# A change to a kernel

A Trainium2 kernel in raw Bass. Each change is traced through the code before it is run; then its result is given, and at the end why.

## The inputs

From the reference program:

~~~python
D_MODEL = 1024
BATCH = 1
SEQ = 512
DEPTH = 2
HEAD_DIM = 64
N_GROUP_HEADS = 4
GROUP_WIDTH = N_GROUP_HEADS * HEAD_DIM
MIX_WIDTH = 4 * GROUP_WIDTH
MLA_Q_RANK = 256
MLA_KV_RANK = 128
MLA_NOPE = 64
MLA_ROPE = 32
MLA_V = 64
SWA_KV_HEADS = 2
SWA_WINDOW = 128
IDX_HEADS = 8
IDX_DIM = 32
DSA_TOPK = 256
FOX_HEADS = 4
D_FF = 4 * D_MODEL
ROPE_THETA = 10000.0
Q_BLOCK = 128
EPS = 1e-6
IN_SPLITS = (
    MLA_Q_RANK, MLA_KV_RANK, MLA_ROPE,
    GROUP_WIDTH, SWA_KV_HEADS * HEAD_DIM, SWA_KV_HEADS * HEAD_DIM,
    GROUP_WIDTH, GROUP_WIDTH, GROUP_WIDTH, IDX_HEADS * IDX_DIM, IDX_DIM, IDX_HEADS,
    GROUP_WIDTH, GROUP_WIDTH, GROUP_WIDTH, FOX_HEADS,
)
IN_WIDTH = sum(IN_SPLITS)
DEPTH_2 = 1
HEADS_PER_GROUP = 8
ATTN_GROUPS = ((128, 1), (512, 4), (2048, 16))
N_GROUPS = len(ATTN_GROUPS)
N_ATTN_HEADS = N_GROUPS * HEADS_PER_GROUP
ATTN_WIDTH = HEADS_PER_GROUP * HEAD_DIM
QKV_WIDTH = N_GROUPS * 3 * ATTN_WIDTH
BLOCK = 128
POOL_WINDOWS = (2, 4, 8, 16)
def setup_inputs(seed=0):
    out = dict(first_inputs(seed))
    for name, value in second_inputs(seed + 1).items():
        if name != "x":
            out[name + "_2"] = value
    return out
def setup_inputs(seed=0):
    import zlib
    import numpy as np
    out = dict(_drawn_inputs(seed))
    spreads = {}
    factors = {'mla_q_norm': 8.0,
     'mla_kv_norm': 6.039,
     'swa_sinks': 8.0,
     'fox_b_f': 2.867,
     'norm_g_2': 3.683,
     'b_ada_2': 8.0,
     'pool_scale_2': 3.308}
    for name, (base, spread) in spreads.items():
        noise = np.random.default_rng([zlib.crc32(name.encode()), seed]).standard_normal(out[name].shape)
        drawn = base * np.exp(spread * noise) if base else spread * noise
        out[name] = __import__('jax').numpy.asarray(drawn.astype(out[name].dtype))
    for name, factor in factors.items():
        out[name] = (out[name] * factor).astype(out[name].dtype)
    return out
~~~

## The kernel

This version passes the check below. Parts that the changes do not touch are left out, as marked.

~~~python
from contextlib import ExitStack
import itertools
import math
import numpy as np
import concourse.bass as bass
from concourse import mybir
F32 = mybir.dt.float32
F32R = mybir.dt.float32r
BF16 = mybir.dt.bfloat16
ALU = mybir.AluOpType
ACT = mybir.ActivationFunctionType
AX = mybir.AxisListType
P = 128
# ... lines 14 to 57 left out
GOES_TO = ((0, 1, None), (0, 1, P_A11), (0, 0, None), (1, 0, None), (1, 0, P_S1), (0, 0, P_S2), (1, 1, None))
# ... lines 59 to 122 left out
SIDE = ([("L",)] + [("U", t) for t in range(TT)] + [("K",)]
# ... lines 124 to 174 left out
    before = np.where(j > i, 0.0, NEG)
# ... lines 176 to 260 left out
    orders, roles = [list(range(RAW_SLOTS))], []
# ... lines 262 to 290 left out
    def add(key, slot, parts=1):
# ... lines 292 to 325 left out
def build(nc, A, out):
    ctx = ExitStack()
    with ctx:
        def sem(name):
            return ctx.enter_context(nc.semaphore(name))
# ... lines 331 to 341 left out
        ones, ident = masks[:, 3 * P:4 * P], masks[:, 4 * P:5 * P]
# ... lines 343 to 483 left out
        G = ctx.enter_context(nc.psum_tensor("G", [P, 4, 512], F32))
        S = ctx.enter_context(nc.psum_tensor("S", [P, 4, 512], F32))
# ... lines 486 to 515 left out
        act_high = {a: sem(f"{a.lower()}_high_ready") for a, _ in PRODUCTS}
        act_low = {a: sem(f"{a.lower()}_low_ready") for a, _ in PRODUCTS}
        squared, bank_summed, sum_taken, half_spent = (
            sem(n) for n in ("squared", "bank_summed", "sum_taken", "half_spent"))
        dve_step = sem("dve_step")
# ... lines 521 to 526 left out
        mod_filled, mod_taken, scaled_ready = sem("mod_filled"), sem("mod_taken"), sem("scaled_ready")
# ... lines 528 to 662 left out
        def second_scalar(act, last_piece):
# ... lines 664 to 689 left out
            def exponentials2(g, i):
                it = item_base(g) + i
                _, m, tile0, tiles, blocks = ITEMS2[g][i]
# ... lines 693 to 723 left out
            def host2(job):
                dst = far if job == Z_JOB else qkv[:, 4 * block_of(job):4 * block_of(job) + 4]
                for pos in range(32):
                    if pos == 15:
                        ahead(job, 0)
                    if pos >= 16 and pos % 4 == 3:
# ... lines 730 to 733 left out
                        to, bank = dst[:, t, :], G[:, t, :]
# ... lines 735 to 738 left out
                    for _ in range(HOSTED2[job].get(pos, 0)):
# ... lines 740 to 750 left out
            for n in range(4):
# ... lines 752 to 754 left out
                for t in range(TT):
                    act.wait_ge(bank_filled, unit2(GATE_JOBS + n) + t + 1)
                    act.activation(gates[n][:, t, :], G[:, t, :], ACT.Sigmoid).then_inc(bank_drained, 1)
# ... lines 758 to 776 left out
        def second_vector(dve, step, root, normal_rows):
# ... lines 778 to 810 left out
            for t in range(TT):
                normal_half(t, 0)
                if t == TT - 1:
                    for n in range(2):
                        at = slice(512 * n, 512 * n + 512)
                        ins = dve.tensor_tensor(gate_row[:, at], G[:, 2 + n, :], gate_row[:, at], ALU.add)
                    ins.then_inc(mod_taken, 1)
                if t == 1:
                    dve.wait_ge(mod_filled, 2)
                    step.done(dve.tensor_tensor(mod[:], G[:, 1, 0:2 * KT], mod_b[:], ALU.add))
# ... lines 821 to 830 left out
            def row_maxima(g, i):
                it = item_base(g) + i
                _, m, tile0, tiles, blocks = ITEMS2[g][i]
# ... lines 834 to 857 left out
            def take_output(g, i):
                it = item_base(g) + i
                _, m, tile0, tiles, _ = ITEMS2[g][i]
# ... lines 861 to 916 left out
            step.done(ins)
            for t in range(TT):
                ins = dve.tensor_tensor(sum_a[:, t, ov], sum_a[:, t, ov], sig_z[:, t, :], ALU.mult)
            ins.then_inc(z_rows_ready, 1)
            for t in range(TT):
                ins = dve.tensor_tensor(zp_rows[:, t, :], zp_rows[:, t, :], sig_zp[:, t, :], ALU.mult)
            step.done(ins)
            step.done(dve.memset(win[:, :, 0:PAD], 0.0))
            for g, w in enumerate(POOL_WINDOWS):
                u = u_rows[:, g, :]
                step.done(dve.tensor_copy(win[:, 0, PAD:], u))
                at = 0
                for n in range(g + 1):
                    step.done(dve.tensor_tensor(win[:, 1 + n % 2, PAD:], win[:, at, PAD:],
                                                win[:, at, PAD - 2 ** n:PAD + SEQ - 2 ** n], ALU.add))
                    at = 1 + n % 2
                step.done(dve.scalar_tensor_tensor(u, win[:, at, PAD:], 1.0 / w, win[:, 0, PAD:], ALU.mult, ALU.subtract))
                step.done(dve.tensor_tensor(win[:, at, PAD:2 * PAD], win[:, at, PAD:2 * PAD], inv_count[:, g, :], ALU.mult))
                ins = dve.tensor_tensor(u[:, 0:PAD], win[:, at, PAD:2 * PAD], win[:, 0, PAD:2 * PAD], ALU.subtract)
                ins.then_inc(pooled_ready, 1)
                dve.wait_ge(pooled_ready, g + 1)
            for k in range(4):
                dve.wait_ge(tr_filled, TR2_Z + k + 1)
                two_parts(at_hi[:, k, :], at_lo[:, k, :], S[:, k, :]).then_inc(tr_drained, 1)
            for g in range(4):
                dve.wait_ge(small_filled, SM2_POOL + g + 1)
                full = win[:, g % 2, PAD:]
                dve.scalar_tensor_tensor(full, S[:, g % 2, :], pool_gain[:, g:g + 1], zp_rows[:, g, :], ALU.mult,
                                         ALU.mult).then_inc(small_drained, 1)
                dve.wait_ge(small_drained, SM2_POOL + g + 1 + PAIR_CREDIT)
                step.done(two_parts(pt_hi[:, g, :], pt_lo[:, g, :], full))
            dve.engine_nop().then_inc(split_ready, 1)
            dve.wait_ge(bank_drained, unit2(BRANCH) + UNITS_CREDIT)
            for e in range(2):
                for t in range(TT):
                    a = gates[e][:, t, :]
                    dve.wait_ge(bank_filled, unit2(BRANCH + e) + t + 1)
                    dve.tensor_tensor(a, a, G[:, t, :], ALU.mult).then_inc(bank_drained, 1)
                for t in range(TT):
                    a, b = gates[e][:, t, :], gates[2 + e][:, t, :]
                    dve.wait_ge(bank_filled, unit2(BRANCH + e) + TT + t + 1)
                    dve.tensor_tensor(b, b, G[:, t, :], ALU.mult).then_inc(bank_drained, 1)
                    dve.wait_ge(bank_drained, unit2(BRANCH + e) + TT + t + 1 + UNITS_CREDIT)
                    step.done(dve.tensor_tensor(a, a, b, ALU.add))
                    two_parts(h_hi[:, 4 * e + t, :], h_lo[:, 4 * e + t, :], a).then_inc(split_ready, 1)
            gate_weights()
            dve.wait_ge(gain2_loaded, 16)
            step.done(dve.tensor_scalar(gain_row[:], gain_row[:], -0.5, None, ALU.mult))
            for j in range(2):
                at = slice(512 * j, 512 * j + 512)
                for t in range(TT):
                    dve.wait_ge(bank_filled, unit2(OUT2 + j) + t + 1)
                    if not j:
                        tmp = win[:, t % 2, PAD:]
                        dve.tensor_tensor(tmp, G[:, t, :], gate_row[:, at], ALU.mult).then_inc(bank_drained, 1)
                        dve.wait_ge(bank_drained, unit2(OUT2) + t + 1 + UNITS_CREDIT)
                        dve.tensor_tensor(X[:, t, at], X[:, t, at], tmp, ALU.add).then_inc(x_added, 1)
                        dve.wait_ge(x_added, t + 1)
                        dve.tensor_tensor(left_rows[:, t, :], X[:, t, at], gain_row[:, at], ALU.mult)
                        continue
                    dve.tensor_tensor(X[:, t, at], X[:, t, at], G[:, t, :], ALU.add).then_inc(x_added, 1)
                    dve.wait_ge(x_added, TT + t + 1)
                    if t == 0:
                        dve.wait_ge(half_squared, 4 * TT + TT)
                        step.done(dve.tensor_scalar(sumsq[:], halves[:, 0, 0], EPS, None, ALU.add))
                    else:
                        scaled_row(t - 1)
                    mean_square(t)
            scaled_row(TT - 1)
        def second_tensor(pe, three, product, in_rows, in_columns, turn):
            def all_drained(job):
                pe.wait_ge(bank_drained, unit2(job) + UNITS_CREDIT)
            def every_fourth(hi, lo):
                return lambda t, k, s, kk: (hi[:, k, t::STRIDE], lo[:, k, t::STRIDE], w_hi[:, s, kk, :], w_lo[:, s, kk, :])
            pe.wait_ge(ada_ready, 1)
            pe.wait_ge(bank_drained, UNIT0 + UNITS_CREDIT)
            for n in range(2):
                at = slice(2 * D_MODEL + 512 * n, 2 * D_MODEL + 512 * n + 512)
                ins = pe.matmul(G[:, 2 + n, :], ones, ada_sum[:, at], start=True, stop=True)
            ins.then_inc(mod_filled, 1)
# ... lines 997 to 1002 stand in the diff
                for k in range(HALF_K):
                    ins = pe.transpose(S[:, k, P * t:P * t + P], xn2[:, t, P * k:P * k + P], ident)
                    if t == TT - 1:
                        ins.then_inc(tr_filled, 1)
            pe.wait_ge(mod_taken, 1)
            for _ in range(10):
                pe.transpose(G[:, TT - 1, 0:P], ident, ident)
            def column_ready(k):
                pe.wait_ge(tr_drained, TR2_NORM + k + 1 + PAIR_CREDIT)
            def second_half_turned(pos):
                if pos < TT * HALF_K and pos % TT == TT - 1:
                    k = HALF_K + pos // TT
                    if k == HALF_K:
                        pe.wait_ge(xn2_ready, 2 * TT)
                    turn(S[:, k % 4, :], lambda t: xn2[:, t, P * k:P * k + P])
            def give_scores(g, i):
                it = item_base(g) + i
                _, m, tile0, tiles, blocks = ITEMS2[g][i]
                if it >= 2:
                    pe.wait_ge(o_drained, OV0 + it - 1 + PAIR_CREDIT)
                q = slice(P * m, P * m + P)
                k = q if g else slice(P * (m + 1 - blocks), P * m + P)
                queries, keys, _ = places(g)
                for n in range(tiles):
                    for e in range(2):
                        at = slice(HD * e, HD * e + HD)
                        dst = own(g, by_tile(g, S[:, 2 * (it % 2) + e, :]), blocks)[:, n, :]
                        ins = pe.matmul(dst, queries[at, tile0 + n, q], keys[at, tile0 + n, k], start=True, stop=True)
                ins.then_inc(score_filled, 1)
            def give_probs(g, i):
                it = item_base(g) + i
                blocks = ITEMS2[g][i][4]
                pe.wait_ge(prob2_ready, it + 1)
                for e, filled in enumerate((even2_filled, odd2_filled)):
                    for b in range(4):
                        if not g and blocks == 1 and b % 2 == 0:
                            continue
                        ins = pe.transpose(S[:, 2 * (it % 2) + e, P * b:P * b + P], prob2[:, it % 2, e, P * b:P * b + P], ident)
                    ins.then_inc(filled, 1)
            def give_output(g, i):
                it = item_base(g) + i
                _, m, tile0, tiles, blocks = ITEMS2[g][i]
                pe.wait_ge(even2_taken, it + 1)
                pe.wait_ge(odd2_taken, it + 1)
                values = places(g)[2]
                for n in range(tiles):
                    for e in range(2):
                        h = 2 * (tile0 + n) + e
                        dst = S[:, 2 * (it % 2), HD * (2 * n + e):HD * (2 * n + e) + HD]
                        for b in range(blocks):
                            place = n if g else 2 * n + 2 - blocks + b
                            ins = pe.matmul(dst, prob2[:, it % 2, e, P * place:P * place + P],
                                            values[:, m + 1 - blocks + b, HD * h:HD * h + HD],
                                            start=b == 0, stop=b == blocks - 1)
                ins.then_inc(o_filled, 1)
            def side2():
                for gn, g in enumerate(B2_GROUPS):
                    all_drained(QKV + 3 * gn + 3)
                    for before, now in host_order(g):
                        if before is not None:
                            give_probs(g, before)
                        if now is not None:
                            give_scores(g, now)
                        yield
                        if before is not None:
                            give_output(g, before)
                            yield
            steps2 = side2()
            def host2(job):
                def step2(pos):
                    for _ in range(HOSTED2[job].get(pos, 0)):
                        next(steps2)
                return step2
            for gn, g in enumerate(B2_GROUPS):
                for s in range(3):
                    job = QKV + 3 * gn + s
                    rows = every_fourth(h_hi, h_lo) if g else in_rows(h_hi, h_lo)
                    product(unit2(job), piece2(job), rows if s == 2 else in_columns(h_hi, h_lo),
                            tile_ready=column_ready if job == QKV else None,
                            hosted=second_half_turned if job == QKV else host2(job))
# ... lines 1083 to 1105 left out
            for e in range(2):
                for half, (hi, lo) in enumerate(((at_hi, at_lo), (pt_hi, pt_lo))):
                    pe.wait_ge(low_ready, piece2(BRANCH + e) + half + 1 + RAW_SLOTS)
                    for t in range(TT):
                        unit = unit2(BRANCH + e) + TT * half + t
                        pe.wait_ge(bank_drained, unit + 1)
                        for k in range(4):
                            ins = three(G[:, t, :], w_hi[:, half, k, P * t:P * t + P], w_lo[:, half, k, P * t:P * t + P],
# ... lines 1114 to 1143 left out
        def output_places():
            return [G[HD * e:HD * e + HD, TT - 1, 0:P] for e in range(2)]
# ... lines 1146 to 1152 left out
        def _(sp):
# ... lines 1154 to 1159 left out
            sp.dma_start(ident, c_mask[:, 4 * P:5 * P]).then_inc(ident_loaded, 16)
# ... lines 1161 to 1281 left out
        def _(pool):
# ... lines 1283 to 1346 left out
        def _(act):
# ... lines 1348 to 1375 left out
            for l in range(DEPTH):
# ... lines 1377 to 1407 left out
                def rows_out(job, t, parts):
# ... lines 1409 to 1411 left out
                    if job == JOB_A:
                        for n, (at, width) in enumerate(((0, 256), (256, 128))):
                            junk_at = (3 - n) * P * TT * n + width * t
                            act.activation(squares[:].rearrange("p k n -> p (k n)")[:, junk_at:junk_at + width],
                                           G[:, t, at:at + width], ACT.Square, scale=rstd[:, t:t + 1],
# ... lines 1417 to 1420 left out
                def rows_parts(job, t):
                    if job == JOB_D:
                        return [(dst[:, t, :, 0:HD], G[:, t, at:at + 256].rearrange("p (h d) -> p h d", h=HEADS))
                                for dst, at in ((fox_q, 0), (fox_k, 256))]
                    rows = {JOB_IDX: rows_idx, JOB_B: rows_b, JOB_A: rows_a, JOB_V: rows_v, JOB_C: rows_c}[job]
                    return [(rows[:, t, :], G[:, t, 0:PROJ_N[job]])]
# ... lines 1427 to 1495 left out
                def host(job):
                    for pos in range(32):
# ... lines 1498 to 1501 left out
                        for _ in range(HOSTED[job].get(pos, 0)):
# ... lines 1503 to 1539 left out
                def take_qk(p, units_now):
                    for n in units_now:
                        m, (what, _, at), no = head_width(p), qk_places(p)[n], QK_NO[p, n]
                        if TAKER[no]:
                            act.wait_ge(turn_filled, turns + (no + 1))
                            act.activation(qkT[0:m, p % 2, at, :], G[0:m, turn_bank(no), :], ACT.Copy,
                                           scale=score_scale(p) if what == "q" else 1.0).then_inc(odd_drained, 1)
                def take_probs(i):
# ... lines 1548 to 1551 left out
                    act.activation(probT[:, i % 2, 1, 0:width], G[:, turn_bank(PT_NO[i, 1]), 0:width], ACT.Copy
                                   ).then_inc(odd_drained, 1)
                def take_output(i):
# ... lines 1555 to 1558 left out
                    act.activation(mixed(g, hp)[:, q], G[:, TT - 1, 0:P], ACT.Copy).then_inc(o_drained, 1)
# ... lines 1560 to 1603 left out
                def up_tile(g, j, t):
# ... lines 1605 to 1607 left out
                    act.activation(tile, G[:, t, :].rearrange("p (h n) -> p h n", h=2), ACT.Relu).then_inc(bank_drained, 1)
# ... lines 1609 to 1693 left out
        def _(dve):
# ... lines 1695 to 1738 left out
            dve.tensor_copy(ident_few[:], ident)
            for l in range(DEPTH):
# ... lines 1741 to 1825 left out
                def window_maxima(n):
                    _, hp, qt = SIDE[n]
# ... lines 1828 to 1873 left out
                def window_output(n):
                    _, hp, qt = SIDE[n]
# ... lines 1876 to 1922 left out
                def take_qk(p, units_now):
                    for n in units_now:
                        m, (what, _, at), no = head_width(p), qk_places(p)[n], QK_NO[p, n]
                        if not TAKER[no]:
                            dve.wait_ge(turn_filled, turns + (no + 1))
                            dve.tensor_scalar(qkT[0:m, p % 2, at, :], G[0:m, turn_bank(no), :], score_scale(p) if what == "q" else 1.0,
# ... lines 1929 to 1937 left out
                def take_probs(i):
# ... lines 1939 to 1942 left out
                    dve.tensor_copy(probT[:, i % 2, 0, 0:width], G[:, turn_bank(PT_NO[i, 0]), 0:width]
# ... lines 1944 to 1975 left out
                def add_to_x(first_unit, col, scale=None, tiles=range(TT)):
                    for t in tiles:
# ... lines 1978 to 1980 left out
                        dve.scalar_tensor_tensor(dst, G[:, t, :], factor, dst, ALU.mult, ALU.add).then_inc(bank_drained, 1)
# ... lines 1982 to 2054 left out
                def scale_rows(g, p, rows=range(2)):
                    if not last or g < FFN_GROUPS - 1:
                        return
                    tokens, half, _ = GOES_TO[p]
# ... lines 2059 to 2173 left out
        def _(pe):
# ... lines 2175 to 2178 left out
            def product(unit, number, operands, n=512, inputs_ready=None, between=None, hosted=None, tile_ready=None):
                for half in range(2):
# ... lines 2181 to 2185 left out
                    for pos, (t, kk) in enumerate(order):
# ... lines 2187 to 2190 left out
                        ins = three(G[:, t, 0:n], *operands(t, half * HALF_K + kk, half, kk),
# ... lines 2192 to 2210 left out
            def turn(bank, parts):
                for t in range(TT):
                    src = parts(t)
                    ins = pe.transpose(bank[0:src.shape[1], P * t:P * t + P], src, ident)
# ... lines 2215 to 2231 left out
            def keep_going(count):
                for _ in range(count):
                    pe.transpose(G[:, TT - 1, 0:P], ident, ident)
            pe.wait_ge(ident_loaded, 16)
            keep_going(20)
            for l in range(DEPTH):
# ... lines 2238 to 2244 left out
                def advance(count):
                    for _ in range(count):
# ... lines 2247 to 2284 left out
                def turn_columns(dst, rows_of):
                    for t in range(TT):
                        ins = pe.transpose(dst[:, P * t:P * t + P], rows_of(t), ident)
# ... lines 2288 to 2323 left out
                def give_more(n):
                    kind = SIDE[n][0]
                    if kind == "P":
                        pe.wait_ge(score_drained, l * LAYER_SC + (SCORE[n] + 1 + PAIR_CREDIT))
                        for e, filled in enumerate((side_even, side_odd)):
                            for b in range(len(window_tiles(n))):
                                ins = pe.transpose(bank(n, e)[:, P * b:P * b + P], prob_b[n % 2][e][:, P * b:P * b + P], ident)
# ... lines 2331 to 2335 left out
                def window_scores(n):
                    _, hp, qt = SIDE[n]
# ... lines 2338 to 2359 left out
                if l == 0:
                    pe.wait_ge(tr_drained, tr + TR_NORM1 + PAIR_CREDIT)
                    for t in range(TT):
                        pe.wait_ge(x_loaded[t], 16)
                        for k in range(HALF_K):
                            ins = pe.transpose(S[:, k, P * t:P * t + P], X[:, t, P * k:P * k + P], ident)
# ... lines 2366 to 2394 left out
                def give_qk(p, units_now):
                    for n in units_now:
                        (what, e, _), no = qk_places(p)[n], QK_NO[p, n]
# ... lines 2398 to 2401 left out
                        for t in range(TT):
                            src = head_rows(p, what, e, t)
                            ins = pe.transpose(G[0:src.shape[1], turn_bank(no), P * t:P * t + P], src, ident)
# ... lines 2405 to 2427 left out
                def give_probs(i):
                    pe.wait_ge(prob_scaled, item0 + (i + 1))
                    for e in range(2):
                        no = PT_NO[i, e]
                        unit_taken(bank_before(no))
                        for b in range(len(key_tiles(i))):
                            ins = pe.transpose(G[:, turn_bank(no), P * b:P * b + P], prob[:, i % 2, e, P * b:P * b + P], ident)
# ... lines 2435 to 2474 left out
                def up_half(g, n):
# ... lines 2476 to 2480 left out
                    for pos, (t, kk) in enumerate(order):
# ... lines 2482 to 2489 left out
                        ins = three(G[:, t, :], w_hi[:, s, kk, at], w_lo[:, s, kk, at], h_hi[:, k, :], h_lo[:, k, :],
# ... lines 2491 to 2547 left out
~~~

## The check

Each version is built for the chip and then run in the instruction-level simulator with its race detector on. The run must end, and the outputs must be finite and agree with the reference within bounds. A version can fail by a data race, a semaphore race, a deadlock, NaN or inf, wrong values, a read of memory that it has not written, or a refusal by the build. The simulator fills memory that was never written with NaN and refuses most reads of bytes that still belong to an earlier tile. The race detector takes semaphore waits and drains, with what follows from them, as order. Queue order serves between TensorE's matmuls and transposes, except in the row-tile case below; on another engine it does not order a compute instruction's write after an earlier compute instruction's read, whatever the distance. It also counts as data races, when nothing orders them, two engines on one PSUM bank and 32-partition quadrant, reads included; two matmuls from different row tiles of one tiling mode into one bank and quadrant; and two Pool instructions in which different Q7 cores both read or both write the same 16 partitions, the cores being counted from each operand's start partition. A wait on an engine's compute instruction covers its earlier compute instructions. Most reads of SBUF or PSUM bytes last written under another tensor's name are refused, padding included.

## Change 1, to the kernel above

~~~diff
--- before.py
+++ after.py
@@ -997,6 +997,8 @@
             for k in range(2 * KT):
                 ins = pe.matmul(G[:, 1, k:k + 1], ada_sum[:, P * k:P * k + P], ones[:, 0:1], start=True, stop=True)
             ins.then_inc(mod_filled, 1)
+            for _ in range(12):
+                pe.transpose(G[:, 0, 0:P], ident, ident)
             pe.wait_ge(tr_drained, TR2_NORM + PAIR_CREDIT)
             for t in range(TT):
                 pe.wait_ge(xn2_ready, t + 1)
~~~

### Trace

1. The diff has one hunk, in `second_tensor`. After `ins.then_inc(mod_filled, 1)` on the eighteen-line set-up's column matmuls, it adds twelve `pe.transpose(G[:, 0, 0:P], ident, ident)`. It touches PSUM bank 0 of G, columns 0 to 127, on all 128 partitions, and reads `ident` in SBUF. No semaphore, shape, count or index elsewhere changes.

2. Operand legality. `ident` is `masks[:, 4 * P:5 * P]`, a 128 by 128 slice, and the output is 128 by 128 F32, or 512 bytes per partition inside one 2 KiB bank. The call is the same form as `keep_going`, with only the bank index changed. `ident` comes from `sp.dma_start(ident, ...).then_inc(ident_loaded, 16)`, and the tensor queue passed `pe.wait_ge(ident_loaded, 16)` before its first layer. The bytes are therefore written, under their own name, long before. The tile is the full array, so no second row tile arises.

3. Could an earlier reader of bank 0 still be active? The block opens with `pe.wait_ge(bank_drained, UNIT0 + UNITS_CREDIT)`. The meaning of that form can be checked against `dve.wait_ge(bank_drained, unit2(OUT2) + t + 1 + UNITS_CREDIT)`, placed directly after the drain of unit `unit2(OUT2) + t`: a value u + CREDIT means that units 0 to u-1 are all drained. So the opening wait asks that every unit before UNIT0 is drained, whichever bank it used. That includes the earlier units in bank 0, such as those read by `dve.scalar_tensor_tensor(dst, G[:, t, :], ...).then_inc(bank_drained, 1)`, whose increment sits on the reader itself. It is a total across both draining engines, so neither can lag.

4. Readers of bank 0 that use other semaphores are the `turn_bank` copies (`odd_drained`) and similar. They belong to attention in a layer, before that layer's feed-forward units reused all four banks. Whether every such hand-over is ordered lies in left-out lines, but the new write comes after those later units and their drains. The same wait already licenses the writes of banks 1, 2 and 3 by the set-up matmuls.

5. Who uses the banks at the moment of the new transposes? `G[:, 2 + n, :]` holds the gate row and `G[:, 1, 0:2 * KT]` holds the modulation columns. DVE reads bank 1 after `dve.wait_ge(mod_filled, 2)` and banks 2 and 3 at `t == TT - 1`. These reads can overlap the twelve transposes in time. The Trainium skill's PSUM page describes collisions per bank and quadrant, and bank 0 is a separate bank from 1, 2 and 3. The clear of written-bits by a transpose also stays within bank 0. Trip 0, trip 6 and trip 11 all hit the same 512 bytes, in queue order on one engine, so they do not conflict with each other.

6. Does anything read bank 0 between here and its next fill? In the printed `second_vector` lines the reads at this stage name only `G[:, 1, ...]` and `G[:, 2 + n, :]`. Lines 778 to 810 and much of `second_scalar` are left out, so a use of bank 0 as scratch there cannot be seen. In the printed TensorE code nothing fills bank 0 between the opening wait and the first QKV product, so there would be no matmul result there to read.

7. Next fill of bank 0: `product(unit2(job), ...)` for job QKV, t = 0. It is issued by the same engine after the transposes, and the skill's TensorE page says that matmuls start and complete in program order. Could identity values be accumulated into? The start flags inside `three` are in left-out lines. However, this block already runs ten transposes into `G[:, TT - 1, 0:P]` just before the same product, and bank 0 also held earlier finished groups. A transpose leaves no state that a first matmul with its start flag keeps.

8. Does the move of `mod_filled` or a later wait matter? The increment stays on the last column matmul, before the transposes, so DVE is released as early as before. The following `pe.wait_ge(tr_drained, TR2_NORM + PAIR_CREDIT)` is unchanged. The transposes wait for nothing and signal nothing, so no cycle can form. They only keep the array busy, and the S transposes start slightly later.

9. Weighing: the riskiest new access is the write of bank 0 against its last drain in the first program. It is closed by `pe.wait_ge(bank_drained, UNIT0 + UNITS_CREDIT)`. The product that follows overwrites the values on the same queue. The remaining doubt is an unseen scratch use of bank 0 by another engine. The forecast is a pass.

Verdict before the run: it passes the check (chance of passing: 94 in 100).

### Result

The version passed the check.

## Why change 1 passed

A near version failed with a data race:

~~~text
PsumBankConflict: PSUM bank conflict (core 0): DVE READ(G) and the earlier PE WRITE(G) both use PSUM bank 1, partitions 0-31, and nothing orders them: the earlier instruction is PE instruction #5812 and engine DVE is only synchronized with PE instructions through #5800.
Prior Instruction I-13984 :  PE Matmult out=[dt.float32@G_set+640:[[2048, 128], [1, 128]]] in=[dt.float32@masks_49_set+512:[[640, 128], [1, 128]], dt.float32@masks_49_set+512:[[640, 128], [1, 128]]] start_tensor_calc=True stop_tensor_calc=True is_transpose=True tile_size=(128, 128) tile_position=(0, 0) 
[cut]
~~~

From that version to this one:

~~~diff
--- before.py
+++ after.py
@@ -999,5 +999,5 @@
             ins.then_inc(mod_filled, 1)
             for _ in range(12):
-                pe.transpose(G[:, 1, P:2 * P], ident, ident)
+                pe.transpose(G[:, 0, 0:P], ident, ident)
             pe.wait_ge(tr_drained, TR2_NORM + PAIR_CREDIT)
             for t in range(TT):
~~~

The twelve transposes follow `ins.then_inc(mod_filled, 1)` on the queue, so that increment does not cover them. DVE, released by `dve.wait_ge(mod_filled, 2)`, then reads `G[:, 1, 0:2 * KT]`. Unless it is ordered after the reads, a write on all 128 partitions after the increment is safe only in a bank that nobody is reading: `G[:, 0, 0:P]` is bank 0, while the pending reads use bank 1 and `G[:, 2 + n, :]`, banks 2 and 3.

The near version wrote `G[:, 1, P:2 * P]`. The message's output `G_set+640` is 512 + 128, which is bank 1 from column 128: disjoint columns, same bank. DVE was synchronised with PE through #5800 and the colliding write is #5812, twelve later. The read is likely the `mod` addition, since the message is cut before naming it.

The deciding rule stands in the message and in the Trainium skill's PSUM page: two engines may not use one bank and quadrant unordered, whatever the columns. Earlier bank-0 drains are covered by `pe.wait_ge(bank_drained, UNIT0 + UNITS_CREDIT)`. Later products write bank 0 on the same queue.

On a chip. No chip run of this version is shown, and a pass in the simulator leaves that open.

The trace in hindsight. The forecast was right. Step 5 decided it: bank 0 is apart from banks 1, 2 and 3, which DVE may be reading. Step 3 correctly closed the earlier drains with the `UNIT0` wait. Step 1 is false in "eighteen-line set-up": the set-up, from `pe.wait_ge(ada_ready, 1)` to the second `mod_filled` increment, is nine lines. Steps 4, 6 and 7 rested partly on left-out lines, namely the earlier hand-overs, a scratch use of bank 0, and the start flags inside `three`. The run settles these for the simulator: no race and no wrong value appeared.

To carry over. When TensorE filler writes are added after a semaphore increment, check that their PSUM bank and quadrant are not ones that another engine reads under that increment, unless the writes are ordered after that read; disjoint columns of the same bank do not help.
